# A change to a kernel

A Trainium2 kernel in Tile. Each change is traced through the code before it is run; then its result is given, and at the end why.

## The inputs

From the reference program:

~~~python
D_MODEL = 1024
BATCH = 1
SEQ = 512
DEPTH = 1
CHUNK = 64
GMLP_BLOCK = 128
GMLP_GROUPS = 4
GMLP_WIDTH = D_MODEL
GMLP_GROUP_DIM = GMLP_WIDTH // GMLP_GROUPS
SB_HEADS = 16
SB_HEAD_DIM = 64
SB_WIDTH = SB_HEADS * SB_HEAD_DIM
SB_QBLOCK = 128
D_FF = 2816
N_BRANCHES = 2
D_IN = 2 * GMLP_WIDTH + 3 * SB_WIDTH + N_BRANCHES * D_MODEL
EPS = 1e-6
HEAD_DIM = 64
N_SWA_HEADS = 8
N_SWA_KV = 2
WINDOW = 128
BLOCK = 128
N_DSA_HEADS = 4
N_IDX_HEADS = 4
IDX_DIM = 64
TOPK_MAX = 256
N_MEM_HEADS = 4
MEM_LEN = 256
N_BRANCH = 3
D_FF_2 = 4 * D_MODEL
ROPE_THETA = 10000.0
SWA_WIDTH = N_SWA_HEADS * HEAD_DIM
SWA_KV_WIDTH = N_SWA_KV * HEAD_DIM
DSA_WIDTH = N_DSA_HEADS * HEAD_DIM
MEM_WIDTH = N_MEM_HEADS * HEAD_DIM
IN_SPLITS = (SWA_WIDTH, SWA_KV_WIDTH, SWA_KV_WIDTH,
             DSA_WIDTH, HEAD_DIM, HEAD_DIM,
             N_IDX_HEADS * IDX_DIM, IDX_DIM, N_IDX_HEADS,
             MEM_WIDTH, N_BRANCH * D_MODEL)
D_IN_2 = sum(IN_SPLITS)
_drawn_inputs = setup_inputs
def setup_inputs(seed=0):
    out = dict(first_inputs(seed))
    for name, value in second_inputs(seed + 1).items():
        if name != "x":
            out[name + "_2"] = value
    return out
def setup_inputs(seed=0):
    import zlib
    import numpy as np
    out = dict(_drawn_inputs(seed))
    spreads = {}
    factors = {'b_gate': 4.069,
     'gmlp_ln_g': 3.45,
     'gmlp_ln_b': 3.111,
     'g_mix_2': 4.772,
     'b_gate_2': 28.043,
     'sinks_2': 64.0,
     'g_mem_2': 8.0,
     'g_mlp_2': 8.763,
     'g_final_2': 8.246}
    for name, (base, spread) in spreads.items():
        noise = np.random.default_rng([zlib.crc32(name.encode()), seed]).standard_normal(out[name].shape)
        drawn = base * np.exp(spread * noise) if base else spread * noise
        out[name] = __import__('jax').numpy.asarray(drawn.astype(out[name].dtype))
    for name, factor in factors.items():
        out[name] = (out[name] * factor).astype(out[name].dtype)
    return out
~~~

## The kernel

This version passes the check below. Parts that the changes do not touch are left out, as marked.

~~~python
import heapq
from contextlib import ExitStack
import numpy as np
import concourse.bass as bass
import concourse.tile as tile
from concourse import mybir
from concourse._compat import with_exitstack
F32 = mybir.dt.float32
F32R = mybir.dt.float32r
I32 = mybir.dt.int32
AF = mybir.ActivationFunctionType
ALU = mybir.AluOpType
AX = mybir.AxisListType
P = 128
T = 512
D = 1024
KC = D // P
NB = T // P
FF = 2816
FF2 = 4096
EPS = 1e-6
NEG = -1e30
GONE = -3e38
TOPK = 128
VECS = [
    ("ff1_norm", 8), ("mix_norm", 8), ("ff2_norm", 8), ("final_norm", 8), ("g_mix_2", 8),
    ("g_mem_2", 8), ("g_mlp_2", 8), ("g_final_2", 8), ("b_gate", 16), ("b_gate_2", 24),
    ("gmlp_ln_g", 8), ("gmlp_ln_b", 8),
]
VOFF = {}
_o = 0
for _n, _k in VECS:
    VOFF[_n] = _o
    _o += _k
NV = _o
C_ID, C_ONE, C_CAUS, C_FREQ, C_END = 0, 128, 256, 384, 385
R_ID, R_TRI, R_NEG, R_SB, R_ROT, R_SWA, R_CAUS, R_END = 0, 128, 256, 384, 512, 640, 896, 1024
def _constants():
# ... lines 39 to 45 left out
    cf[:, C_FREQ] = freq[i % 32]
    cr = np.zeros((P, R_END), np.float32)
    cr[:, R_ID:R_ID + P] = np.eye(P)
    cr[:, R_TRI:R_TRI + P] = np.where(i[:, None] >= i[None, :], -1.0, 0.0)
    cr[:, R_NEG:R_NEG + P] = -1.0
    cr[:, R_SB:R_SB + P] = np.where(i[:, None] >= i[None, :], NEG, 0.0)
    rot = np.zeros((P, P), np.float32)
    for m in range(P):
        if m % 64 < 32:
            rot[m + 32, m] = -1.0
        else:
            rot[m - 32, m] = 1.0
    cr[:, R_ROT:R_ROT + P] = rot
    s = np.arange(2 * P)
    dist = i[:, None] + P - s[None, :]
    cr[:, R_SWA:R_SWA + 2 * P] = np.where((dist >= 0) & (dist < P), 0.0, NEG)
    cr[:, R_CAUS:R_CAUS + P] = np.where(i[None, :] > i[:, None], NEG, 0.0)
    return cf, cr
@with_exitstack
def two_blocks_kernel(ctx: ExitStack, tc: tile.TileContext, a, out, dbg=None, NS=50, NT=14, WB=3, LAS=2, LAD=6, BK=(3, 3, 2),
                      LAT={}):
    nc = tc.nc
    V, S, G, PE = nc.vector, nc.scalar, nc.gpsimd, nc.tensor
    pool = ctx.enter_context(tc.tile_pool(name="sb", bufs=1))
    psum = ctx.enter_context(tc.tile_pool(name="ps", bufs=1, space=bass.MemoryType.PSUM))
    ctx.enter_context(tc.manual_schedule(engines={mybir.EngineType.PE}))
    count = [0]
    def nm(s):
        count[0] += 1
        return f"{s}{count[0]}"
    def slot(dt=F32):
        return pool.tile([P, T], dt, tag="slot", bufs=NS, name=nm("s"))
    def tmp(dt=F32):
        return pool.tile([P, T], dt, tag="tmp", bufs=NT, name=nm("t"))
    def small(n):
        return pool.tile([P, n], F32, tag="small", bufs=24, name=nm("c"))
    def bank(tag, bufs):
        return psum.tile([P, T], F32, tag=tag, bufs=bufs, name=nm(tag))
    def pj():
        return bank("pj", BK[0])
    def pz():
        return bank("z", BK[1])
    def pm():
        return bank("m", BK[2])
    def f(x):
        return x.bitcast(F32)
    table = {"load": None, "used": []}
    order = mybir.DependencyInfo(mybir.DependencyClass.NoSync, mybir.DependencyReason.DATA)
    def use_set(name):
        i = S.preload_act_table_set(name).ins
        for u in table["used"]:
            tc.add_manual_dep(i, u.name, order, reason="table")
        table["load"], table["used"] = i, [i]
    def act(*args, **kw):
        i = S.activation(*args, **kw).ins
        tc.add_manual_dep(i, table["load"].name, order, reason="table")
        table["used"].append(i)
    def split(src, dt_slot=slot, scale=None, n=T):
        h = dt_slot(F32R)
        l = dt_slot(F32R)
        split_to(h[:, :n], l[:, :n], src, scale)
        return h, l
    def split_to(h, l, src, scale=None):
        if scale is None:
            S.activation(h, src, AF.Copy)
            V.tensor_tensor(l, src, f(h), op=ALU.subtract)
        else:
            S.activation(h, src, AF.Copy, scale=scale)
            V.scalar_tensor_tensor(l, src, scale, f(h), op0=ALU.mult, op1=ALU.subtract)
    prog = []
    clk = [0.0]
    heap = []
    seq = [0]
    def later(fn, cost, delay):
        seq[0] += 1
        heapq.heappush(heap, (clk[0] + delay, seq[0], fn, cost))
    def emit_next():
        r, _, fn, cost = heapq.heappop(heap)
        clk[0] = max(clk[0], r)
        fn()
        clk[0] += cost
    def pump():
        while heap and heap[0][0] <= clk[0]:
            emit_next()
    def mmt(n):
        return max(n, 256) / 2400.0
    def blk(units, fn):
        prog.append((units, fn))
    def do(fn):
        def g(us):
            fn()
            return iter(())
        prog.append(([], g))
    def wait(pred):
        def fn():
            while not pred():
                emit_next()
        do(fn)
    def unit(name, k0, nk, c0, w=P, rk0=None, rnk=None, rc0=None, rw=None):
        rk0 = k0 if rk0 is None else rk0
        rnk = nk if rnk is None else rnk
        rc0 = c0 if rc0 is None else rc0
        rw = w if rw is None else rw
        return (name, k0, nk, c0, w, (name, rk0, rnk, rc0, rw))
    def pair_unit(name, k0, nk, i, base=0):
        return unit(name, k0, nk, base + i * P, rc0=base + (i // 2) * 256, rw=256)
    wap = {n: v[0] for n, v in a.items() if len(v.shape) == 3}
    raws = {}
    def load_raw(key):
        name, rk0, rnk, rc0, rw = key
        r = pool.tile([P, rnk, rw], F32, tag="raw", bufs=3, name=nm("raw"))
        nc.sync.dma_start(r, wap[name][rk0 * P:(rk0 + rnk) * P, rc0:rc0 + rw].rearrange("(k p) c -> p k c", p=P))
        raws[key] = r
    def split_unit(u):
        name, k0, nk, c0, w, key = u
        r = raws[key]
        src = r[:, k0 - key[1]:k0 - key[1] + nk, c0 - key[3]:c0 - key[3] + w]
        h = pool.tile([P, nk, w], F32R, tag="wh", bufs=WB, name=nm("wh"))
        l = pool.tile([P, nk, w], F32R, tag="wl", bufs=WB, name=nm("wl"))
        split_to(h, l, src)
        return h, l
    def run():
        flat = [u for us, _ in prog for u in us]
        done = {}
        st = {"s": 0, "d": 0, "b": 0}
        def ahead():
            while st["d"] < min(st["b"] + LAD, len(flat)):
                if flat[st["d"]][5] not in raws:
                    load_raw(flat[st["d"]][5])
                st["d"] += 1
            while st["s"] < min(st["b"] + LAS, len(flat)):
                done[st["s"]] = split_unit(flat[st["s"]])
                st["s"] += 1
        ahead_ref.append(ahead)
        for us, fn in prog:
            n = len(us)
            i0 = st["b"]
            if n:
                st["b"] += n
                ahead()
            for _ in fn([done.pop(i0 + i) for i in range(n)]):
                pump()
            pump()
        while heap:
            emit_next()
    ahead_ref = []
    def mm3(o, wh, wl, xh, xl, first, last, skip=False):
        PE.matmul(o, wh, xh, start=first, stop=False, skip_group_check=skip)
        PE.matmul(o, wh, xl, start=False, stop=False, skip_group_check=skip)
        PE.matmul(o, wl, xh, start=False, stop=last, skip_group_check=skip)
    def dense(o, units, xs, n=T):
        ks = [(u, k) for u in units for k in range(u[0].shape[1])]
        for i, ((wh, wl), k) in enumerate(ks):
            xh, xl = xs[i]
            mm3(o, wh[:, k, :], wl[:, k, :], xh, xl, i == 0, i == len(ks) - 1)
            clk[0] += 3 * mmt(n)
            yield
    cf = pool.tile([P, C_END], F32, name="cf")
    nc.sync.dma_start(cf, a["const_f"])
    vrows = pool.tile([P, P], F32, name="vrows")
    V.memset(vrows, 0.0)
    x_rows = a["x"][0].rearrange("(n p) d -> p n d", p=P)
    x_in = []
    def load_x(c):
        xc = slot()
        nc.sync.dma_start(xc.rearrange("p (n d) -> p n d", n=NB), x_rows[:, :, c * P:(c + 1) * P])
        x_in.append(xc)
    def load_vec(n, k):
        src = a[n]
        if len(src.shape) == 3:
            src = src.rearrange("a b c -> a (b c)")
        if len(src.shape) == 2:
            src = src.rearrange("a b -> (a b)")
        nc.gpsimd.dma_start(vrows[VOFF[n]:VOFF[n] + k, :], src.rearrange("(k p) -> k p", p=P))
    for n, k in VECS:
        load_vec(n, k)
    for c in range(KC):
        load_x(c)
    cr = pool.tile([P, R_END], F32R, name="cr")
    for i in range(0, R_END, T):
        c0 = tmp()
        nc.gpsimd.dma_start(c0, a["const_r"][:, i:i + T])
        V.tensor_copy(cr[:, i:i + T], c0)
    ident = cf[:, C_ID:C_ID + P]
    ones = cf[:, C_ONE:C_ONE + P]
    ident_r = cr[:, R_ID:R_ID + P]
    mhalf = pool.tile([P, 8], F32, name="mhalf")
    V.memset(mhalf, -0.5)
    cols = pool.tile([P, P], F32, name="cols")
    t = pm()
    PE.transpose(t[:, :P], vrows, ident)
    V.tensor_copy(cols, t[:, :P])
    def col(name, i):
        return cols[:, VOFF[name] + i:VOFF[name] + i + 1]
    fg = pool.tile([P, 8], F32, name="fg")
    V.tensor_tensor(fg, cols[:, VOFF["final_norm"]:VOFF["final_norm"] + 8],
                    cols[:, VOFF["g_mix_2"]:VOFF["g_mix_2"] + 8], op=ALU.mult)
    bh = pool.tile([P, 40], F32, name="bh")
    V.tensor_scalar(bh, cols[:, VOFF["b_gate"]:VOFF["b_gate"] + 40], 0.5, None, op0=ALU.mult)
    xT = [pool.tile([P, T], F32, tag="xT", bufs=8, name=f"xT{c}") for c in range(KC)]
    class Norm:
        def __init__(self):
            self.gx, self.ss, self.ss2, self.rb, self.todo = [], None, None, None, []
        def when(self, fn):
            if self.rb is None:
                self.todo.append(fn)
            else:
                fn()
        def ready(self, rb):
            self.rb = rb
            for fn in self.todo:
                fn()
            self.todo = []
    def norm_chunk(n, c, g, fin=None):
        h = slot(F32R)
        l = slot(F32R)
        S.activation(h, xT[c], AF.Copy, scale=g)
        V.scalar_tensor_tensor(l, xT[c], g, f(h), op0=ALU.mult, op1=ALU.subtract)
        n.gx.append((h, l))
        norm_sq(n, c, fin)
    def norm_sq(n, c, fin=None):
        sq = tmp()
        S.activation(sq, xT[c], AF.Square)
        if n.ss is None:
            n.ss = sq
        else:
            V.tensor_tensor(sq, n.ss, sq, op=ALU.add)
            n.ss = sq
        if fin is not None:
            sq = tmp()
            S.activation(sq, xT[c], AF.Square, scale=fin)
            if n.ss2 is None:
                n.ss2 = sq
            else:
                V.tensor_tensor(sq, n.ss2, sq, op=ALU.add)
                n.ss2 = sq
    def col_sums(ss):
        p = pm()
        for b in range(NB):
            PE.matmul(p[:, 2 * b:2 * b + 2], ss[:, b * P:(b + 1) * P], ones[:, :2], start=b == 0, stop=b == NB - 1,
                      skip_group_check=True)
        return p[:, :8].rearrange("p (b e) -> p b e", e=2)[:, :, 0]
    def diag(c4):
        dg = tmp()
        for b in range(NB):
            V.tensor_scalar(dg[:, b * P:(b + 1) * P], ident, c4[:, b:b + 1], None, op0=ALU.mult)
        return dg
    def bcast(dg):
        p = pm()
        PE.matmul(p, ones, dg, start=True, stop=True)
        rb = pool.tile([P, T], F32, tag="rb", bufs=2, name=nm("rb"))
        S.activation(rb, p, AF.Copy)
        return rb
    def rsqrt4(src, scale):
        ms = small(4)
        V.tensor_scalar(ms, src, scale, EPS, op0=ALU.mult, op1=ALU.add)
        r = small(4)
        G.tensor_tensor(r, ms, mhalf[:, :4], op=ALU.pow)
        return r
    def norm_finish(n):
        def sums():
            n.col = rsqrt4(col_sums(n.ss), 1.0 / D)
            dg = diag(n.col)
            later(lambda: n.ready(bcast(dg)), 0.9, 3.2)
        later(sums, 0.45, 2.8)
    n0 = Norm()
    def turn_x(c):
        p = pz()
        for b in range(NB):
            PE.transpose(p[:, b * P:(b + 1) * P], x_in[c][:, b * P:(b + 1) * P], ident)
        V.tensor_copy(xT[c], p)
        norm_chunk(n0, c, col("ff1_norm", c))
    for c in range(KC):
        do(lambda c=c: turn_x(c))
    do(lambda: norm_finish(n0))
    def ffn(n, wg, wu, wd, after):
        NF = FF // P
        hid = {}
        def up(fc):
            def fn(us):
                pg, pu = pj(), pj()
                yield from dense(pg, us[:1], n.gx)
                def gate_part():
                    g1 = tmp()
                    V.tensor_tensor(g1, pg, n.rb, op=ALU.mult)
                    act(g1, g1, AF.Silu)
                    hid[fc] = g1
                n.when(gate_part)
                yield from dense(pu, us[1:], n.gx)
                def up_part():
                    g1 = hid[fc]
                    u1 = tmp()
                    V.tensor_tensor(u1, pu, n.rb, op=ALU.mult)
                    V.tensor_tensor(u1, u1, g1, op=ALU.mult)
                    hid[fc] = split(u1)
                n.when(up_part)
            blk([pair_unit(wg, 0, KC, fc), pair_unit(wu, 0, KC, fc)], fn)
        def down(k0, nk, dc, last):
            def fn(us):
                p = pj()
                yield from dense(p, us, [hid[k0 + i] for i in range(nk)])
                V.scalar_tensor_tensor(xT[dc], p, 0.5, xT[dc], op0=ALU.mult, op1=ALU.add)
                if last:
                    after(dc)
            blk([pair_unit(wd, k0, nk, dc)], fn)
        parts(NF, up, down, 1)
    def parts(nf, up, down, ahead):
        done = 0
        for k0 in range(0, nf, 8):
            nk = min(8, nf - k0)
            while done < min(nf, k0 + nk + ahead):
                up(done)
                done += 1
            for dc in range(KC):
                down(k0, nk, dc, k0 + nk == nf)
    n1 = Norm()
    do(lambda: use_set("silu_and_others"))
    ffn(n0, "ff1_w_gate", "ff1_w_up", "ff1_w_down", lambda c: norm_chunk(n1, c, col("mix_norm", c)))
    do(lambda: norm_finish(n1))
    HP = 8
    qkv = {}
    yb = {}
    ybs = {}
    def proj(n, units, done):
        def fn(us):
            p = pj()
            yield from dense(p, us, n.gx)
            n.when(lambda: done(p))
        blk(units, fn)
    def scaled(n, p):
        s = tmp()
        V.tensor_tensor(s, p, n.rb, op=ALU.mult)
        return s
    def rows_from(s, put, n=T):
        def fn():
            p = pm()
            for b in range(n // P):
                PE.transpose(p[:, b * P:(b + 1) * P], s[:, b * P:(b + 1) * P], ident)
            put(split(p[:, :n], n=n))
        later(fn, 0.45, LAT.get("rows", 5.0))
    heads = {"have": 0, "next": 0, "busy": False, "done": 0}
    def head_start():
        h = heads["next"]
        if heads["busy"] or h >= 2 * heads["have"]:
            return
        heads["next"] += 1
        heads["busy"] = True
        sb_head(h)
    def pair_ready(j, v):
        qkv["v", j] = v
        heads["have"] = j + 1
        later(head_start, 2.2, 0.0)
    def sb_proj(j):
        base = 2 * D
        proj(n1, [pair_unit("w_in", 0, KC, j, base)],
             lambda p: qkv.update({("q", j): split(scaled(n1, p), scale=0.125)}))
        proj(n1, [pair_unit("w_in", 0, KC, j, base + D)], lambda p: qkv.update({("k", j): split(scaled(n1, p))}))
        proj(n1, [pair_unit("w_in", 0, KC, j, base + 2 * D)],
             lambda p: rows_from(scaled(n1, p), lambda v: pair_ready(j, v)))
    def sb_head(h):
        j, r0 = h // 2, 64 * (h % 2)
        qh, ql = qkv["q", j]
        kh, kl = qkv["k", j]
        vh, vl = qkv["v", j]
        rs = slice(r0, r0 + 64)
        banks = [(pz(), 384), (pz(), 384), (pz(), 512)]
        lay = {2: (0, 0, 256), 3: (0, 256, 128), 1: (1, 0, 384), 0: (2, 0, 512)}
        of = [(2, 3), (1,), (0,)]
        ls, ws = [], []
        for sb in (2, 3, 1, 0):
            bk, o, n = lay[sb]
# ... lines 417 to 422 left out
            PE.matmul(zo, kl[rs, ks], qh[rs, ts], start=False, stop=False, skip_group_check=True)
            PE.matmul(z[:, o:o + P], ident_r, cr[:, R_SB:R_SB + P], start=False, stop=sb != 2, skip_group_check=True)
        for z, n in banks:
            e = tmp()[:, :n]
# ... lines 427 to 431 left out
        def cums(i):
            z, zn = banks[i]
            for sb in of[i]:
                _, o, n = lay[sb]
                for jb in range(sb, NB):
                    jk, jo, jn = lay[jb]
                    w = cr[:, R_TRI:R_TRI + P] if jb == sb else cr[:, R_NEG:R_NEG + P]
                    zo = z[:, o + n - jn:o + n]
                    last = jb == NB - 1 and sb != 2
                    PE.matmul(zo, w, ls[jk][0][:, jo:jo + jn], start=False, stop=False, skip_group_check=True)
                    PE.matmul(zo, w, ls[jk][1][:, jo:jo + jn], start=False, stop=last, skip_group_check=True)
# ... lines 443 to 445 left out
            if i < 2:
                later(lambda: cums(i + 1), (0.75, 0.9)[i], LAT.get("cums", 2.3))
            else:
                def free():
                    heads["busy"] = False
                    head_start()
                later(free, 2.2 if h + 1 < 2 * heads["have"] else 0, LAT.get("free", 1.2))
                later(pv, 1.77, LAT.get("pv", 4.5))
        def pv():
            p = pm()
            for sb in range(NB):
                bk, o, n = lay[sb]
                vs = slice(sb * P, (sb + 1) * P)
                mm3(p[:, sb * P:], vh[:, vs], vl[:, vs], ws[bk][0][:, o:o + n], ws[bk][1][:, o:o + n], sb == 0, sb == NB - 1,
                    skip=True)
            if r0 == 0:
                yb[j] = slot()
            V.tensor_copy(yb[j][rs, :], p[rs, :])
            heads["done"] += 1
        later(lambda: cums(0), 0.86, LAT.get("c0", 6.0))
    do(lambda: use_set("natural_log_exp_and_others"))
    for j in range(HP):
        sb_proj(j)
    def gate(n, wname, base, i, bcol):
        th = {}
        def fn(us):
            p = pj()
            yield from dense(p, us, n.gx)
            s = slot()
            V.tensor_tensor(s, p, n.rb, op=ALU.mult)
            def tanh():
                act(s, s, AF.Tanh, bias=bcol, scale=0.5)
            if table["next"]:
                table["next"].append(tanh)
            else:
                tanh()
            th[0] = s
        blk([pair_unit(wname, 0, KC, i, base)], fn)
        return th
    merged = {}
    table["next"] = []
    def gates_begin():
        table["next"] = [lambda: use_set("gelu_and_others")]
    def gates_go():
        for fn in table["next"]:
            fn()
        table["next"] = []
    do(gates_begin)
    gb = [gate(n1, "w_in", 6 * D, dc, bh[:, 8 + dc:9 + dc]) for dc in range(KC)]
    wait(lambda: heads["done"] == 16)
    do(gates_go)
    do(lambda: ybs.update({j: split(yb.pop(j)) for j in range(HP)}))
    def branch_b(dc):
        def fn(us):
            p = pj()
            yield from dense(p, us, [ybs[j] for j in range(KC)])
            m = slot()
            V.scalar_tensor_tensor(m, gb[dc].pop(0), 1.0, p, op0=ALU.add, op1=ALU.mult)
            merged[dc] = m
        blk([pair_unit("w_branch_b", 0, KC, dc)], fn)
    for dc in range(KC):
        branch_b(dc)
    gm = {}
    def gm_const():
        ws = tmp()
        nc.sync.dma_start(ws.rearrange("p (g s) -> p g s", g=4), a["gmlp_w_s"][0].rearrange("g t s -> t g s"))
        V.memset(ws.rearrange("p (g s) -> p g s", g=4)[0:64, :, 64:P], 0.0)
        bs = tmp()
        nc.sync.dma_start(bs, a["gmlp_b_s"].rearrange("a g t -> a (g t)").to_broadcast([P, T]))
        def turn():
            p = pm()
            for g in range(4):
                PE.transpose(p[:, g * P:(g + 1) * P], ws[:, g * P:(g + 1) * P], ident)
            gm["w"] = split(p)
            later(sums, 0.45, 2.0)
        def sums():
            p = pm()
            PE.matmul(p, cr[:, R_NEG:R_NEG + P], gm["w"][0], start=True, stop=False)
            PE.matmul(p, cr[:, R_NEG:R_NEG + P], gm["w"][1], start=False, stop=True)
            rw = tmp()
            S.activation(rw, p, AF.Copy, scale=-1.0)
            r = [slot(), slot()]
            for c in range(KC):
                gs = slice((c // 2) * P, (c // 2 + 1) * P)
                V.scalar_tensor_tensor(r[c // 4][:, (c % 4) * P:(c % 4 + 1) * P], rw[:, gs], col("gmlp_ln_b", c), bs[:, gs],
                                       op0=ALU.mult, op1=ALU.add)
            gm["r"] = r
        later(turn, 0.45, 6.0)
    do(gm_const)
    ya = {}
    yas = {}
    uu = {}
    def gm_v(hf):
        st = {}
        def part(q):
            def fn(us):
                if q == 0:
                    st["p"] = [pz(), pz(), pz(), pm()]
                wh, wl = us[0]
                for b in range(NB):
                    ts = slice(b * P, (b + 1) * P)
                    for k in range(2):
                        xh, xl = n1.gx[2 * q + k]
                        o = st["p"][b]
                        first, last = q == 0 and k == 0, q == 3 and k == 1
                        PE.matmul(o, xh[:, ts], wh[:, k, :], start=first, stop=False)
                        PE.matmul(o, xl[:, ts], wh[:, k, :], start=False, stop=False)
                        PE.matmul(o, xh[:, ts], wl[:, k, :], start=False, stop=last)
                        clk[0] += 3 * mmt(T)
                        yield
                    if q == 3:
                        norm_v(b)
            blk([unit("w_in", 2 * q, 2, D + hf * T, w=T, rk0=4 * (q // 2), rnk=4)], fn)
        def norm_v(b):
            v = tmp()
            act(v, st["p"][b], AF.Gelu, scale=n1.col[:, b:b + 1])
            mv = small(4)
            for g in range(2):
# ... lines 564 to 576 left out
    def gm_u(c):
        def done(p):
            u = slot()
            V.tensor_tensor(u, p, n1.rb, op=ALU.mult)
            act(u, u, AF.Gelu)
            uu[c] = u
            if c % 4 == 3:
                for i in range(4):
                    later(lambda i=i: gm_mix(c - 3 + i), 1.3, 1.5 + 1.5 * i)
        proj(n1, [pair_unit("w_in", 0, KC, c)], done)
    def gm_mix(c):
        g, hf = c // 2, c // 4
        wh, wl = gm["w"]
        gs = slice(g * P, (g + 1) * P)
        p = pm()
        cs = slice((c % 4) * P, (c % 4 + 1) * P)
        for b in range(NB):
            vh, vl = gm["v", hf][b]
            mm3(p[:, b * P:(b + 1) * P], vh[:, cs], vl[:, cs], wh[:, gs], wl[:, gs], b == 0, b == NB - 1, skip=True)
        s = slot()
        V.scalar_tensor_tensor(
            s.rearrange("p (b t) -> p b t", b=NB), p.rearrange("p (b t) -> p b t", b=NB), col("gmlp_ln_g", c),
            gm["r"][c // 4].rearrange("p (c t) -> p c t", c=4)[:, c % 4:c % 4 + 1, :].to_broadcast([P, NB, P]),
            op0=ALU.mult, op1=ALU.add)
        V.tensor_tensor(s, s, uu.pop(c), op=ALU.mult)
# ... lines 602 to 605 left out
    for hf in range(2):
        gm_v(hf)
        for c in range(4 * hf, 4 * hf + 4):
            gm_u(c)
    ga = [gate(n1, "w_in", 5 * D, dc, bh[:, dc:dc + 1]) for dc in range(KC)]
    msp = {}
    wait(lambda: len(yas) == KC)
    def branch_a(dc):
        def fn(us):
            p = pj()
            yield from dense(p, us, [yas[c] for c in range(KC)])
            m = tmp()
            V.scalar_tensor_tensor(m, ga[dc].pop(0), 1.0, p, op0=ALU.add, op1=ALU.mult)
            V.tensor_tensor(m, m, merged.pop(dc), op=ALU.add)
            msp[dc] = split(m)
        blk([pair_unit("w_branch_a", 0, KC, dc)], fn)
    for dc in range(KC):
        branch_a(dc)
    def w_out(name, xs, after):
        def one(dc):
            def fn(us):
                p = pj()
                yield from dense(p, us, [xs[c] for c in range(KC)])
                V.scalar_tensor_tensor(xT[dc], p, 0.5, xT[dc], op0=ALU.mult, op1=ALU.add)
                after(dc)
            blk([pair_unit(name, 0, KC, dc)], fn)
        for dc in range(KC):
            one(dc)
# ... lines 634 to 636 left out
    def chain(stages, end=None):
        def go(i):
            if i == len(stages):
                if end:
                    end()
                return
            fn, cost, delay = stages[i]
            def one():
                fn()
                go(i + 1)
            later(one, cost, delay)
        go(0)
# ... lines 649 to 703 left out
        def turn(c2):
            h, l = slot(F32R), slot(F32R)
            for e in range(2):
                c = 2 * c2 + e
                p = pm()
                for b in range(2):
                    PE.transpose(p[:, b * P:(b + 1) * P], xs[b, c // 4][:, (c % 4) * P:(c % 4 + 1) * P], ident)
                es = slice(e * 256, (e + 1) * 256)
                split_to(h[:, es], l[:, es], p[:, :256], col("g_mem_2", c))
                mem["x"].append((h[:, es], l[:, es]))
        for c2 in range(4):
            later(lambda c2=c2: turn(c2), 0.43, 12.0 + 2.0 * c2)
    def mem_kv(i):
        def fn(us):
            p = pj()
            yield from dense(p[:, :256], us, mem["x"], n=256)
            if i < 2:
                mem["k", i] = split(p[:, :256], n=256)
            else:
                s = tmp()
                S.activation(s[:, :256], p[:, :256], AF.Copy)
                rows_from(s, lambda v: mem.update({("v", i - 2): v}), 256)
        blk([pair_unit("w_mem_kv_2", 0, KC, i)], fn)
# ... lines 727 to 744 left out
            def spread():
                rb = bcast(dg)
                rb1 = bcast(dg1)
                for k in ("sin", "cos"):
                    V.tensor_tensor(rope[k], rope[k], rb, op=ALU.mult)
                n3.ready(rb)
                for c in range(KC):
                    later(lambda c=c: V.scalar_tensor_tensor(xT[c], xT[c], col("final_norm", c), rb1, op0=ALU.mult,
                                                             op1=ALU.mult), 0, 10.0 + 2.0 * c)
# ... lines 754 to 763 left out
        def fn():
            q = pm()
            PE.matmul(q, cr[:, R_ROT:R_ROT + P], sh, start=True, stop=False)
            PE.matmul(q, cr[:, R_ROT:R_ROT + P], sl, start=False, stop=True)
            s = tmp()
            V.tensor_tensor(s, q, rope["sin"], op=ALU.mult)
            V.tensor_tensor(o, o, s, op=ALU.add)
            put(o)
        later(fn, 0.43, LAT.get("rot", 4.5))
    def twice(s, r0):
        h, l = slot(F32R), slot(F32R)
        rs = slice(r0, r0 + 64)
        for o in (0, 64):
            S.activation(h[o:o + 64, :], s[rs, :], AF.Copy)
        for o in (0, 64):
            V.tensor_tensor(l[o:o + 64, :], s[rs, :], f(h)[rs, :], op=ALU.subtract)
        return h, l
    W2 = "w_in_2"
    qk2 = {}
    def proj2(c0, done):
        proj(n3, [unit(W2, 0, KC, c0)], done)
    def soft_from(parts, n, mx, sink=None):
# ... lines 786 to 790 left out
        ps = []
# ... lines 792 to 808 left out
    def soft(parts, n, sink=None):
        mx = small(4)
        i = 0
        for v in parts:
            k = v.shape[1]
            V.tensor_reduce(mx[:, i:i + k], v, axis=AX.X, op=ALU.max)
            i += k
        return soft_from(parts, n, mx, sink)
    def probs_T(ps, c):
        p = pm()
        for i, pr in enumerate(ps):
            PE.transpose(p[:, i * P:(i + 1) * P], pr[:, c * P:(c + 1) * P], ident)
        return split(p, tmp)
    def scores(o, q, k, rs, ts, ks, first, last):
        (qh, ql), (kh, kl) = q, k
        PE.matmul(o, qh[rs, ts], kh[rs, ks], start=first, stop=False, skip_group_check=True)
        PE.matmul(o, qh[rs, ts], kl[rs, ks], start=False, stop=False, skip_group_check=True)
        PE.matmul(o, ql[rs, ts], kh[rs, ks], start=False, stop=last, skip_group_check=True)
    def hrows(h):
        return slice(64 * (h % 2), 64 * (h % 2) + 64)
    og = {}
    ogs = {}
    def og_done(key, nk):
        if dbg:
            for i in range(nk):
                dbg(f"o{key}{i}", og[key, i])
        for i in range(nk):
            ogs[key, i] = split(og.pop((key, i)))
# ... lines 837 to 841 left out
        def head(h):
            z = pz()
            scores(z[:, :nk], qk2["qi", h // 2], qk2["ki"], hrows(h), ts, slice(0, nk), True, True)
            w = qk2["wi"][:, 4 * tb + h:4 * tb + h + 1]
            r = tmp()[:, :nk]
            S.activation(r, z[:, :nk], AF.Relu)
            if h == 0:
                V.tensor_scalar(acc, r, w, None, op0=ALU.mult)
            else:
                V.scalar_tensor_tensor(acc, r, w, acc, op0=ALU.mult, op1=ALU.add)
            if h == 3:
                V.tensor_tensor(acc[:, tb * P:], acc[:, tb * P:], cf[:, C_CAUS:C_CAUS + P], op=ALU.add)
        def best(r):
            m8 = small(8)
            V.max(m8, acc)
            V.match_replace(out=acc, in_to_replace=m8, in_values=acc, imm_value=GONE)
            if r == TOPK // 8 - 1:
                V.tensor_scalar(acc, acc, 0.5 * GONE, NEG, op0=ALU.is_ge, op1=ALU.mult)
                sel[tb] = acc
        chain([(lambda h=h: head(h), 3 * mmt(nk), 1.2) for h in range(4)]
              + [(lambda r=r: best(r), 0.0, LAT.get("topk", 7.0)) for r in range(TOPK // 8)])
    def dsa_attn(tb, end):
# ... lines 864 to 869 left out
        def head(h):
# ... lines 871 to 873 left out
            if tb == 0:
                PE.matmul(z[:, :nk], ident_r, cr[:, R_CAUS:R_CAUS + P], start=False, stop=True, skip_group_check=True)
                S.activation(s[:, :nk], z[:, :nk], AF.Copy)
                V.tensor_reduce(mx[:, h:h + 1], s[:, :nk], axis=AX.X, op=ALU.max)
            else:
                V.tensor_tensor_reduce(s[:, :nk], z[:, :nk], sel[tb], op0=ALU.add, op1=ALU.max, scale=1.0, scalar=NEG,
                                       accum_out=mx[:, h:h + 1])
# ... lines 881 to 883 left out
        def turn(c):
            if c <= tb:
                pts[c] = probs_T(st["p"], c)
            if c >= 1:
                c -= 1
                if c == 0:
                    st["o"] = pm()
                vh, vl = qk2["vd"]
                vs = slice(c * P, (c + 1) * P)
                mm3(st["o"], vh[:, vs], vl[:, vs], pts[c][0], pts[c][1], c == 0, c == tb)
                pts.pop(c)
        def put():
            o = st["o"]
            if tb == 0:
                og["d", 0], og["d", 1] = slot(), slot()
            for h in range(4):
                rs = hrows(h)
                S.activation(og["d", h // 2][rs, ts], o[rs, h * P:(h + 1) * P], AF.Copy)
            end()
        chain([(lambda h=h: head(h), 3 * mmt(nk), 1.2) for h in range(4)]
              + [(lambda c=c: turn(c), 1.1, LAT.get("soft", 7.0) if c == 0 else 3.5) for c in range(tb + 2)], put)
    sk = {}
    def swa(n, kv, end):
# ... lines 907 to 912 left out
        def score():
            parts = []
            for e in range(2):
                z = pz()
                for i in range(2):
                    o = z[:, i * nk:(i + 1) * nk]
                    scores(o, qk2["qs", 2 * kv + i], qk2["ks", kv], hrows(e), ts, slice(s0, s0 + nk), i == 0, False)
                    PE.matmul(o, ident_r, cr[:, R_SWA + 2 * P - nk:R_SWA + 2 * P], start=False, stop=i == 1,
                              skip_group_check=True)
                parts.append(z[:, :2 * nk].rearrange("p (k n) -> p k n", k=2))
            st["p"] = soft(parts, nk, sink=sk[0][:, 4 * kv:4 * kv + 4])
        def turn():
            for c in range(nc_):
                pts[c] = probs_T(st["p"], c)
        def pv():
            o = pm()
            vh, vl = qk2["vs"]
            for c in range(nc_):
                vs = slice(s0 + c * P, s0 + (c + 1) * P)
                mm3(o, vh[:, vs], vl[:, vs], pts[c][0], pts[c][1], c == 0, c == nc_ - 1)
            if n == 0:
                og["s", 2 * kv], og["s", 2 * kv + 1] = slot(), slot()
            for g in range(4):
                e, i = g // 2, g % 2
                S.activation(og["s", 2 * kv + i][hrows(e), ts], o[64 * kv:64 * kv + 64, g * P:(g + 1) * P], AF.Copy)
            end()
        chain([(score, 1.72, 0.0), (turn, 0.43 * nc_, LAT.get("soft", 7.0)), (pv, 0.65 * nc_, 4.5)])
    def mem_attn(tb, end):
        ts = slice(tb * P, (tb + 1) * P)
        st = {}
        def score():
            parts = []
            for e in range(2):
                z = pz()
                for i in range(2):
                    scores(z[:, i * 256:(i + 1) * 256], qk2["qm", i], mem["k", i], hrows(e), ts, slice(0, 256), i == 0, i == 1)
                parts.append(z.rearrange("p (k n) -> p k n", k=2))
            st["p"] = soft(parts, 256)
        def turn():
            st["t"] = [probs_T(st["p"], c) for c in range(2)]
        def pv():
            o = pm()
            for c in range(2):
                ph, pl = st["t"][c]
                vs = slice(c * P, (c + 1) * P)
                for i in range(2):
                    vh, vl = mem["v", i]
                    oi, hi, li = (x.rearrange("p (e i t) -> p i e t", e=2, i=2)[:, i] for x in (o, ph, pl))
                    mm3(oi, vh[:, vs], vl[:, vs], hi, li, c == 0 and i == 0, c == 1 and i == 1, skip=True)
            if tb == 0:
                og["m", 0], og["m", 1] = slot(), slot()
            for g in range(4):
                e, i = g // 2, g % 2
                S.activation(og["m", i][hrows(e), ts], o[hrows(e), g * P:(g + 1) * P], AF.Copy)
            end()
        chain([(score, 1.29, 0.0), (turn, 0.86, LAT.get("soft", 7.0)), (pv, 1.29, 4.5)])
    def in_turn(jobs, gap, end=None):
        left = [len(jobs)]
        def one_done():
            left[0] -= 1
            if not left[0] and end:
                end()
        def go(i):
            jobs[i](one_done)
            if i + 1 < len(jobs):
                later(lambda: go(i + 1), 0, gap)
        go(0)
    def sinks():
        s8 = small(8)
        nc.sync.dma_start(s8, a["sinks_2"].to_broadcast([P, 8]))
        sk[0] = pool.tile([P, 8], F32, name="sk")
        for kv in range(2):
            for e in range(2):
                o = 4 * kv + 2 * e
                V.tensor_copy(sk[0][:, o:o + 2], s8[:, 4 * kv:4 * kv + 4].rearrange("p (i e) -> p e i", e=2)[:, e])
    do(sinks)
    def qi(i):
        proj2(1152 + i * P, lambda p: rotate(p, lambda o: qk2.update({("qi", i): split(o)})))
    def ki_wi():
        def done(p):
            s = scaled(n3, p)
            def turn():
                q = pm()
                for b in range(NB):
                    PE.transpose(q[:, b * P:(b + 1) * P], s[:, b * P:(b + 1) * P], ident)
                wi = pool.tile([P, 16], F32, name="wi")
                V.tensor_scalar(wi.rearrange("p (b h) -> p b h", b=NB), q.rearrange("p (b c) -> p b c", b=NB)[:, :, 64:68],
                                1.0 / 16, None, op0=ALU.mult)
                qk2["wi"] = wi
            later(turn, 0.43, 4.0)
            def put(o):
                qk2["ki"] = twice(o, 0)
                for i, tb in enumerate((3, 2, 1)):
                    later(lambda tb=tb: dsa_index(tb), 0, LAT.get("index", 6.0) + 7 * i)
            rotate(p, put)
        proj2(1408, done)
    def ks():
        def put(o):
            qk2["ks", 0] = twice(o, 0)
            qk2["ks", 1] = twice(o, 64)
        proj2(512, lambda p: rotate(p, put))
    def vs():
        proj2(640, lambda p: rows_from(scaled(n3, p), lambda v: qk2.update({"vs": v})))
    swas = []
    swa_at = [0]
    def swa_next():
        i = swa_at[0]
        if i < len(swas):
            swa_at[0] += 1
            swas[i](lambda: og_done("s", 4) if i == 2 * NB - 1 else None)
        if i < 2 * NB - 1:
            later(swa_next, 0, LAT.get("swa", 7.0))
    def qs(i):
        def put(o):
            qk2["qs", i] = split(o, scale=0.125)
            if i % 2:
                swas.extend(lambda e, n=n: swa(n, i // 2, e) for n in range(NB))
                if i == 1:
                    later(swa_next, 0, 5.0)
        proj2(i * P, lambda p: rotate(p, put))
    def kd_vd():
        def done(p):
            s = scaled(n3, p)
            v = tmp()
            V.tensor_copy(v[0:64, :], s[64:128, :])
            S.activation(v[64:128, :], s[64:128, :], AF.Copy)
            rows_from(v, lambda x: qk2.update({"vd": x}))
            rotate(p, lambda o: qk2.update({"kd": twice(o, 0)}))
        proj2(1024, done)
    def qd(i):
        def put(o):
            qk2["qd", i] = split(o, scale=0.125)
        proj2(768 + i * P, lambda p: rotate(p, put))
    def qm(i):
        def done(p):
            qk2["qm", i] = split(scaled(n3, p), scale=0.125)
            if i == 1:
                later(lambda: in_turn([lambda e, tb=tb: mem_attn(tb, e) for tb in range(NB)], LAT.get("mem", 6.0),
                                      lambda: og_done("m", 2)), 0, 5.0)
        proj2(1476 + i * P, done)
# ... lines 1053 to 1055 left out
    def dsa_go():
        tb = dsa["next"]
        if tb == NB:
            og_done("d", 2)
        elif tb == 0 or tb in sel:
            dsa["next"] += 1
            dsa_attn(tb, lambda: later(dsa_go, 0, 0.5))
        else:
            later(dsa_go, 0, 2.0)
    def gate2(gi, dc):
        return gate(n3, W2, 1732 + gi * D, dc, bh[:, 16 + gi * 8 + dc:17 + gi * 8 + dc])
    def branch(gi, key, nk, wname, dcs):
        first, last = key == "m", key == "d"
        wait(lambda: (key, nk - 1) in ogs)
        for dc in dcs:
            g = gate2(gi, dc)
            def fn(us, dc=dc, g=g):
                p = pj()
                yield from dense(p, us, [ogs[key, i] for i in range(nk)])
                m = slot() if first else tmp()
                V.scalar_tensor_tensor(m, g.pop(0), 1.0, p, op0=ALU.add, op1=ALU.mult)
                if not first:
                    V.tensor_tensor(m if last else mg[dc], m, mg[dc], op=ALU.add)
                else:
                    mg[dc] = m
                if last:
                    ms[dc] = split(m)
                    mg.pop(dc)
            blk([unit(wname, 0, nk, dc * P, rc0=(dc // 4) * T, rw=T)], fn)
        if dcs[-1] == KC - 1:
            do(lambda: [ogs.pop((key, i)) for i in range(nk)])
    qm(0)
    qm(1)
    qi(0)
    qi(1)
    ki_wi()
    ks()
    vs()
    qs(0)
    qs(1)
    branch(2, "m", 2, "w_proj_mem_2", range(4))
    qs(2)
    qs(3)
    branch(2, "m", 2, "w_proj_mem_2", range(4, 8))
    kd_vd()
    qd(0)
    qd(1)
    do(lambda: later(dsa_go, 0, 6.0))
    branch(0, "s", 4, "w_proj_swa_2", range(8))
    branch(1, "d", 2, "w_proj_dsa_2", range(8))
    n4 = Norm()
    w_out("w_out_2", ms, lambda c: norm_chunk(n4, c, col("g_mlp_2", c)))
    do(lambda: norm_finish(n4))
    n5 = Norm()
    hid2 = {}
    oT = {}
    def up2(fc):
        def fn(us):
            p = pj()
            yield from dense(p, us, n4.gx)
            def done():
                h = tmp()
                V.scalar_tensor_tensor(h, p, 0.0, n4.rb, op0=ALU.max, op1=ALU.mult)
                S.activation(h, h, AF.Square)
                hid2[fc] = split(h)
            n4.when(done)
        blk([pair_unit("w_mlp_in_2", 0, KC, fc)], fn)
    def down2(k0, nk, dc, last):
        def fn(us):
            p = pj()
            yield from dense(p, us, [hid2[k0 + i] for i in range(nk)])
            V.tensor_tensor(xT[dc], p, xT[dc], op=ALU.add)
            if last:
                s = tmp()
                S.activation(s, xT[dc], AF.Copy, scale=col("g_final_2", dc))
                norm_sq(n5, dc)
                later(lambda: turn_out(dc, s), 0.43, 2.0)
        blk([pair_unit("w_mlp_out_2", k0, nk, dc)], fn)
    def turn_out(c, s):
        p = pz()
        for b in range(NB):
            PE.transpose(p[:, b * P:(b + 1) * P], s[:, b * P:(b + 1) * P], ident)
        for b in range(NB):
            if c % 4 == 0:
                oT[b, c // 4] = slot()
            S.activation(oT[b, c // 4][:, (c % 4) * P:(c % 4 + 1) * P], p[:, b * P:(b + 1) * P], AF.Copy)
    def end():
        while heap:
            emit_next()
        r = rsqrt4(col_sums(n5.ss), 1.0 / D)
        for (b, hf), o in oT.items():
            V.tensor_scalar(o, o, r[:, b:b + 1], None, op0=ALU.mult)
            nc.sync.dma_start(out[0, b * P:(b + 1) * P, hf * T:(hf + 1) * T], o)
    parts(FF2 // P, up2, down2, 2)
    do(end)
    run()
_INS = [
    "x", "ff1_norm", "ff1_w_gate", "ff1_w_up", "ff1_w_down", "mix_norm", "w_in", "b_gate", "gmlp_ln_g", "gmlp_ln_b",
    "gmlp_w_s", "gmlp_b_s", "w_branch_a", "w_branch_b", "w_out", "ff2_norm", "ff2_w_gate", "ff2_w_up", "ff2_w_down",
    "final_norm", "mem_2", "positions_2", "g_mix_2", "w_in_2", "b_gate_2", "sinks_2", "g_mem_2", "w_mem_kv_2",
    "w_proj_swa_2", "w_proj_dsa_2", "w_proj_mem_2", "w_out_2", "g_mlp_2", "w_mlp_in_2", "w_mlp_out_2", "g_final_2",
]
def kernel(**inputs):
    import concourse.bacc as _bacc
    from concourse.bass_utils import run_bass_kernel_spmd as _run
    nc = _bacc.Bacc("TRN2", target_bir_lowering=False, num_devices=1)
    arrays, args = {}, {}
    def give(name, arr):
        arrays[f"in_{name}_dram"] = arr
        args[name] = nc.dram_tensor(f"in_{name}_dram", arr.shape, mybir.dt.from_np(arr.dtype), kind="ExternalInput").ap()
    for name in _INS:
        give(name, np.ascontiguousarray(inputs[name]))
    for name, arr in zip(("const_f", "const_r"), _constants()):
        give(name, arr)
    out = nc.dram_tensor("out_0_dram", (1, T, D), F32, kind="ExternalOutput").ap()
    with tile.TileContext(nc) as tc:
        two_blocks_kernel(tc, args, out)
    r = _run(nc, [arrays], core_ids=[0])
    return r.results[0]["out_0_dram"]
~~~

## The check

Each version is built for the chip and then run in the instruction-level simulator with its race detector on. The run must end, and the outputs must be finite and agree with the reference within bounds. A version can fail by a data race, a semaphore race, a deadlock, NaN or inf, wrong values, a read of memory that it has not written, or a refusal by the build. The simulator fills memory that was never written with NaN and refuses most reads of bytes that still belong to an earlier tile. Tile gives a tile its slot at its first write; tiles of one tag take their slots in the order in which the code first writes them, while other ready work may be reordered; a deadlock over slots is found when the kernel is built.

## Change 1, to the kernel above

~~~diff
--- before.py
+++ after.py
@@ -217,31 +217,46 @@
         if len(src.shape) == 2:
             src = src.rearrange("a b -> (a b)")
         nc.gpsimd.dma_start(vrows[VOFF[n]:VOFF[n] + k, :], src.rearrange("(k p) -> k p", p=P))
+    use_set("silu_and_others")
+    g_rows = pool.tile([P, P], F32, name="g_rows")
+    V.memset(g_rows, 0.0)
+    nc.sync.dma_start(g_rows[:KC, :], a["ff1_norm"].rearrange("a (k p) -> (a k) p", p=P))
+    first = [unit("ff1_w_gate", 0, KC, 0), unit("ff1_w_up", 0, KC, 0)]
+    load_x(0)
+    load_x(1)
+    load_raw(first[0][5])
+    load_x(2)
+    load_raw(first[1][5])
+    for c in range(3, KC):
+        load_x(c)
     for n, k in VECS:
         load_vec(n, k)
-    for c in range(KC):
-        load_x(c)
     cr = pool.tile([P, R_END], F32R, name="cr")
-    for i in range(0, R_END, T):
-        c0 = tmp()
-        nc.gpsimd.dma_start(c0, a["const_r"][:, i:i + T])
-        V.tensor_copy(cr[:, i:i + T], c0)
     ident = cf[:, C_ID:C_ID + P]
     ones = cf[:, C_ONE:C_ONE + P]
     ident_r = cr[:, R_ID:R_ID + P]
     mhalf = pool.tile([P, 8], F32, name="mhalf")
     V.memset(mhalf, -0.5)
     cols = pool.tile([P, P], F32, name="cols")
+    g_cols = pool.tile([P, KC], F32, name="g_cols")
+    fg = pool.tile([P, 8], F32, name="fg")
+    bh = pool.tile([P, 40], F32, name="bh")
     t = pm()
-    PE.transpose(t[:, :P], vrows, ident)
-    V.tensor_copy(cols, t[:, :P])
+    PE.transpose(t[:, :P], g_rows, ident)
+    V.tensor_copy(g_cols, t[:, :KC])
     def col(name, i):
         return cols[:, VOFF[name] + i:VOFF[name] + i + 1]
-    fg = pool.tile([P, 8], F32, name="fg")
-    V.tensor_tensor(fg, cols[:, VOFF["final_norm"]:VOFF["final_norm"] + 8],
-                    cols[:, VOFF["g_mix_2"]:VOFF["g_mix_2"] + 8], op=ALU.mult)
-    bh = pool.tile([P, 40], F32, name="bh")
-    V.tensor_scalar(bh, cols[:, VOFF["b_gate"]:VOFF["b_gate"] + 40], 0.5, None, op0=ALU.mult)
+    def vectors():
+        for i in range(0, R_END, T):
+            c0 = tmp()
+            nc.gpsimd.dma_start(c0, a["const_r"][:, i:i + T])
+            V.tensor_copy(cr[:, i:i + T], c0)
+        t = pm()
+        PE.transpose(t[:, :P], vrows, ident)
+        V.tensor_copy(cols, t[:, :P])
+        V.tensor_tensor(fg, cols[:, VOFF["final_norm"]:VOFF["final_norm"] + 8],
+                        cols[:, VOFF["g_mix_2"]:VOFF["g_mix_2"] + 8], op=ALU.mult)
+        V.tensor_scalar(bh, cols[:, VOFF["b_gate"]:VOFF["b_gate"] + 40], 0.5, None, op0=ALU.mult)
     xT = [pool.tile([P, T], F32, tag="xT", bufs=8, name=f"xT{c}") for c in range(KC)]
     class Norm:
         def __init__(self):
@@ -313,25 +328,40 @@
         p = pz()
         for b in range(NB):
             PE.transpose(p[:, b * P:(b + 1) * P], x_in[c][:, b * P:(b + 1) * P], ident)
-        V.tensor_copy(xT[c], p)
-        norm_chunk(n0, c, col("ff1_norm", c))
-    for c in range(KC):
-        do(lambda c=c: turn_x(c))
-    do(lambda: norm_finish(n0))
+        if c % 2:
+            V.tensor_copy(xT[c], p)
+        else:
+            S.activation(xT[c], p, AF.Copy)
+        norm_chunk(n0, c, g_cols[:, c:c + 1])
     def ffn(n, wg, wu, wd, after):
         NF = FF // P
         hid = {}
         def up(fc):
             def fn(us):
                 pg, pu = pj(), pj()
-                yield from dense(pg, us[:1], n.gx)
+                if n is n0 and fc == 0:
+                    lag = 2
+                    for c in range(KC + lag):
+                        if c < KC:
+                            turn_x(c)
+                            clk[0] += 0.43
+                        if c >= lag:
+                            k = c - lag
+                            for o, (wh, wl) in ((pg, us[0]), (pu, us[1])):
+                                mm3(o, wh[:, k, :], wl[:, k, :], *n.gx[k], k == 0, k == KC - 1)
+                            clk[0] += 6 * mmt(T)
+                    norm_finish(n)
+                    later(vectors, 0.2, 30.0)
+                else:
+                    yield from dense(pg, us[:1], n.gx)
                 def gate_part():
                     g1 = tmp()
                     V.tensor_tensor(g1, pg, n.rb, op=ALU.mult)
                     act(g1, g1, AF.Silu)
                     hid[fc] = g1
                 n.when(gate_part)
-                yield from dense(pu, us[1:], n.gx)
+                if not (n is n0 and fc == 0):
+                    yield from dense(pu, us[1:], n.gx)
                 def up_part():
                     g1 = hid[fc]
                     u1 = tmp()
@@ -339,7 +369,8 @@
                     V.tensor_tensor(u1, u1, g1, op=ALU.mult)
                     hid[fc] = split(u1)
                 n.when(up_part)
-            blk([pair_unit(wg, 0, KC, fc), pair_unit(wu, 0, KC, fc)], fn)
+            one = n is n0 and fc < 2
+            blk([unit(w, 0, KC, fc * P) if one else pair_unit(w, 0, KC, fc) for w in (wg, wu)], fn)
         def down(k0, nk, dc, last):
             def fn(us):
                 p = pj()
@@ -359,7 +390,6 @@
             for dc in range(KC):
                 down(k0, nk, dc, k0 + nk == nf)
     n1 = Norm()
-    do(lambda: use_set("silu_and_others"))
     ffn(n0, "ff1_w_gate", "ff1_w_up", "ff1_w_down", lambda c: norm_chunk(n1, c, col("mix_norm", c)))
     do(lambda: norm_finish(n1))
     HP = 8
~~~

### Trace

1. The hunks in order.
 - Prologue: `use_set("silu_and_others")` moves to the front. `g_rows` and `g_cols` are new. x loads mix with two `load_raw` calls (tag `raw`, 3 bufs). The writes of `cr`, `cols`, `fg` and `bh` move into `vectors()`.
 - `turn_x`: PSUM is evacuated alternately by VectorE and ScalarE, and the gain comes from `g_cols`. The `do` calls for `turn_x` and `norm_finish` are removed.
 - `up(0)` of the first FFN: x turns are interleaved with matmuls into `pg` and `pu` (tag `pj`, `BK[0]` = 3). `norm_finish(n)` and `later(vectors, 0.2, 30.0)` follow them.
 - The second `dense` is skipped for that block. Units of fc 0 and 1 are 128 wide.
 - The old `do(use_set)` is removed.

2. Prologue names. Is everything called there already defined? `use_set`, `unit`, `load_raw`, `wap` and `raws` all stand above. `V.memset(g_rows, 0.0)` covers all 128 rows, then the DMA writes rows 0..7. The transpose puts chunk c in column c, and `V.tensor_copy(g_cols, t[:, :KC])` copies 8 columns, so `g_cols[:, c:c + 1]` is written before use. `ident` is in `cf`, loaded earlier.

3. Keys. `first[0][5]` is ("ff1_w_gate", 0, 8, 0, 128). `unit(w, 0, KC, 0)` in `blk` gives the same key, so `ahead` finds it in `raws`. fc 1 gets column 128 with width 128. fc 2 is a pair unit with rc0 = 256 and offset 0. All slices lie inside their raw tiles.

4. Raw and split slots. At block 0, b = 2, so loads run to unit 8: G0, U0, G1, U1, G23, U23 over 3 slots. U1 waits for the split of g0, G23 for u0, U23 for g1. Splits run to unit 4: the fourth `wh` waits for `wh` of g0, which is freed after its k = 7 matmuls. Those need only x chunks and earlier splits. No cycle arises here.

5. Interleaved loop. For c = 0 and 1 only `turn_x` runs. At c = 2, chunk 2 is turned and k = 0 multiplies `n.gx[0]`. At c = 9, k = 7 closes both groups. `pg` and `pu` lie in different banks, and each starts with `k == 0`. The Trainium skill's page on PSUM gives `first_mm` a zero region of one bank, so the z-bank transposes between do not disturb them. Values are sound. ScalarE reading PSUM and writing SBUF is legal.

6. Late vectors. Does anything read `cols`, `cr` or `bh` before `vectors` is issued? The first printed read in `prog` order is `col("mix_norm", c)` in the last down part of the first FFN. A steady up block costs 16 * 0.64 = 10.24 on `clk`, so a 30 delay falls about three blocks in, far ahead of that read.

7. Projection banks around the norm. Before the change, `norm_finish(n0)` was called before block 0. Let C be `clk` there. `sums` is due at C + 2.8. Each dense step costs 3 * 512/2400 = 0.64, so `sums` goes out after step 5 at 3.20. It pushes the broadcast for 3.20 + 3.2 = 6.40, and `clk` becomes 3.65. `pg` ends at 5.57. Steps of `pu` give 6.21 and 6.85, where the broadcast is issued. Only two `pj` tiles had been touched by then, so that order was safe.

8. The same count after the change. `norm_finish` now comes after block 0 has already filled pg0 and pu0. Let C be `clk` there. `n.rb` is None, so `gate_part` and `up_part` both go to `n.todo`, leaving pg0 and pu0 unread. Block 0 yields nothing, and the closing `pump()` finds the heap head at C + 2.8 and issues nothing.
 Block 1 begins at C. `dense(pg1)` takes the third `pj` bank. After its fifth step `clk` is C + 3.20. `sums` is issued, its lambda with `bcast(dg)` is due at C + 6.40, and `clk` is C + 3.65. Steps 6 to 8 give 4.29, 4.93 and 5.57. `n.when(gate_part)` queues again.
 `dense(pu1)` then issues k = 0 (clk 6.21) and k = 1 (clk 6.85), and only then does `pump` issue the broadcast.

9. Question: where does pu1 find a bank? It is the fourth `pj` tile, and the tag has 3 slots: pg0, pu0, pg1. Each is read only by a queued part:
 - `V.tensor_tensor(g1, pg, n.rb, op=ALU.mult)`
 - `V.tensor_tensor(u1, pu, n.rb, op=ALU.mult)`
 
 These parts are issued by `n.ready`, after `bcast` has produced `rb` from `PE.matmul(p, ones, dg, start=True, stop=True)`. That matmul stands behind pu1's k = 0 and k = 1 matmuls in the TensorE stream.

10. Could TensorE take the broadcast first? `tc.manual_schedule(engines={mybir.EngineType.PE})` keeps TensorE in written order, which is what the `clk`/`later` machinery is for. The Trainium skill's TensorE page allows only LDWEIGHTS to be pulled ahead, with MATMULs staying in program order. Freedom on VectorE or ScalarE does not help, since their reads need `rb`. The cycle is: pu1's first write waits for the release of pg0, which waits for `gate_part`, which waits for `rb`, which waits for the broadcast matmul, which waits behind pu1.

11. Could the clock differ? The steps in block 1 are counted relative to C, and the only other entry is `vectors` at C + 30. Neither `ahead` nor the left-out lines run in this window or advance `clk`. The count holds.

12. Weighing. Operands, keys, the gain columns and the late constants close. The slot cycle over tag `pj` is certain on every schedule that keeps TensorE's order, and it is met when slots are assigned during the build, before any value exists. The forecast is a deadlock in block 1 of the first FFN.

Verdict before the run: it deadlocks (chance of passing: 4 in 100).

### Result

The version deadlocked.

~~~text
DeadlockException: Deadlock detected!
Tile raw59_300 (needed by I-301, InstDMACopy from kernel.py::157) is waiting for a slot of tag 'raw' of pool 'sb' (bufs=3); all of that tag's slots are held by raw14_125, raw15_127, raw58_298.
Tile pj65_311 (needed by I-350, InstMatmult from kernel.py::193) is waiting for a slot of tag 'pj' of pool 'ps' (bufs=3); all of that tag's slots are held by pj24_145, pj25_146, pj64_310.
Tile wh80_398 (needed by I-400, InstActivation from kernel.py::110) is waiting for a slot of tag 'wh' of pool 'sb' (bufs=3); all of that tag's slots are held by wh22_141, wh60_302, wh62_306.
If the tiles on a line above must be live at the same time, raise bufs= for their tag or give some of them another tag.
  line 1201, in kernel: with tile.TileContext(nc) as tc:
~~~

## Trying a fix

Steps 8 to 10 already found this fault: pj65_311 is pu1, held out by pj24_145 (pg0), pj25_146 (pu0) and pj64_310 (pg1). The raw59 and wh80 waits follow from it, because wh22 is the U1 split that pu1 must consume. The broadcast must be issued before pu1.

~~~diff
--- before.py
+++ after.py
@@ -361,4 +361,6 @@
                     hid[fc] = g1
                 n.when(gate_part)
+                while n is n0 and fc == 1 and n.rb is None:
+                    emit_next()
                 if not (n is n0 and fc == 0):
                     yield from dense(pu, us[1:], n.gx)
~~~

After pg1 the clock is C + 5.57 and the heap holds the broadcast at C + 6.40, with `vectors` at C + 30. The loop issues only the broadcast, and `n.ready` then queues the reads of pg0, pu0 and pg1 before pu1 is written. Once pu1 runs, wh22 frees, so wh80 and then raw59 can proceed. The `m` tag has slots for it. Some risk stays in values and left-out lines that the deadlock hid. Chance of passing: 86 in 100.

The patched version passed the check.

The pass confirms that the broadcast before pu1 breaks the cycle, and that the `raw` and `wh` waits went with it; the patched version was not run on a chip. The patch cures the fault for the check. It moves the broadcast ahead of pu1's first two steps in TensorE order and leaves the interleaved block 0 as the change made it. In `proj` and `up2` the broadcast's place still rests on the clock count, which held in this run.

## Why change 1 failed

The rule is Tile's: a tile takes its slot at its first write and, when the tag is full, waits for an earlier tile's last access, here a read. With TensorE kept in written order, a reader that needs `rb` can free no slot for a matmul written before the broadcast. Before the change, `norm_finish(n0)` preceded block 0, so at most two unread `pj` tiles stood before the broadcast.

On a chip. The build stops while the instructions are being ordered, so no program exists and nothing reaches a chip.

The trace in hindsight. The forecast was right, and by the true cause. Steps 8 to 10 decided it, and their count holds. Step 4 looked at `raw` and `wh` in block 0; the message's lines on those tags concern block 1 and later and fit stalls behind pu1, which the pass of the patched version bears out. Step 11 touches left-out lines only to say that none of them runs in this window. It is wrong to say the same of `ahead`: `run` calls it at the start of block 1, where it asks for raw58 and raw59 and for the splits wh60 and wh62. It does not advance `clk`, so the count is unaffected.

To carry over. When a change moves the start of a deferred normalisation behind the first products it scales, count the PSUM tiles written before the broadcast matmul in TensorE order against the tag's `bufs`. The readers of those products all wait for that broadcast.
